# Moving the early up-projection weight prefetch into the late parts of the output projection, with its tile slots

A Trainium2 kernel in Tile, reviewed for correctness before it was run.

## The reference

~~~python
import math
import jax, jax.numpy as jnp
from jax import lax
import numpy as np
D_MODEL = 1024
BATCH = 1
SEQ = 1024
DEPTH = 1
DIFF_HEADS = 4
DIFF_HEAD_DIM = 64
DIFF_VAL_DIM = 2 * DIFF_HEAD_DIM
RET_HEADS = 4
RET_KEY_DIM = 64
RET_VAL_DIM = 128
D_FF = 256 * ((8 * D_MODEL // 3 + 255) // 256)
CONV_WIDTH = 3
Q_BLOCK = 128
RET_CHUNK = 128
NORM_EPS = 1e-6
SUBLN_EPS = 1e-5
SPLIT_SIZES = (
    DIFF_HEADS * DIFF_HEAD_DIM,
    DIFF_HEADS * DIFF_HEAD_DIM,
    DIFF_HEADS * DIFF_HEAD_DIM,
    DIFF_HEADS * DIFF_HEAD_DIM,
    DIFF_HEADS * DIFF_VAL_DIM,
    RET_HEADS * RET_KEY_DIM,
    RET_HEADS * RET_KEY_DIM,
    RET_HEADS * RET_VAL_DIM,
    RET_HEADS * RET_VAL_DIM,
    D_MODEL,
    D_MODEL,
)
D_IN = sum(SPLIT_SIZES)
kernel_name = 'hybrid_diffattn_retention_convffn'
def _rms(x, eps):
    xf = x.astype(jnp.float32)
    return xf * lax.rsqrt(jnp.mean(xf * xf, axis=-1, keepdims=True) + eps)
def rms_norm(x, g, eps=NORM_EPS):
    return (_rms(x, eps) * g.astype(jnp.float32)).astype(x.dtype)
def diff_attention(q1, q2, k1, k2, v, lam):
    B, S, H, d = q1.shape
    dv = v.shape[-1]
    nb = S // Q_BLOCK
    scale = d ** -0.5
    slopes = 2.0 ** (-8.0 * (jnp.arange(H, dtype=jnp.float32) + 1.0) / H)
    tk = jnp.arange(S)
    k1f, k2f, vf = k1.astype(jnp.float32), k2.astype(jnp.float32), v.astype(jnp.float32)
    def block(args):
        q1b, q2b, i = args
        tq = i * Q_BLOCK + jnp.arange(Q_BLOCK)
        dist = (tq[:, None] - tk[None, :]).astype(jnp.float32)
        bias = jnp.where(dist >= 0, -slopes[:, None, None] * dist, -jnp.inf)
        s1 = jnp.einsum('bqhd,bkhd->bhqk', q1b.astype(jnp.float32), k1f) * scale + bias
        s2 = jnp.einsum('bqhd,bkhd->bhqk', q2b.astype(jnp.float32), k2f) * scale + bias
        a = jax.nn.softmax(s1, axis=-1) - lam * jax.nn.softmax(s2, axis=-1)
        return jnp.einsum('bhqk,bkhe->bqhe', a, vf)
    q1b = q1.reshape(B, nb, Q_BLOCK, H, d).transpose(1, 0, 2, 3, 4)
    q2b = q2.reshape(B, nb, Q_BLOCK, H, d).transpose(1, 0, 2, 3, 4)
    out = lax.map(block, (q1b, q2b, jnp.arange(nb)))
    return out.transpose(1, 0, 2, 3, 4).reshape(B, S, H, dv)
def retention(q, k, v):
    B, S, H, dk = q.shape
    dv = v.shape[-1]
    C = RET_CHUNK
    nc = S // C
    gammas = 1.0 - 2.0 ** (-5.0 - jnp.arange(H, dtype=jnp.float32))
    log_g = jnp.log(gammas)
    idx = jnp.arange(C, dtype=jnp.float32)
    rel = idx[:, None] - idx[None, :]
    inner_decay = jnp.where(rel >= 0, jnp.exp(log_g[:, None, None] * jnp.maximum(rel, 0.0)), 0.0)
    q_decay = jnp.exp(log_g[:, None] * (idx + 1.0))[..., None]
    k_decay = jnp.exp(log_g[:, None] * (C - 1.0 - idx))[..., None]
    chunk_decay = jnp.exp(log_g * C)[None, :, None, None]
    def to_chunks(t):
        return t.astype(jnp.float32).reshape(B, nc, C, H, -1).transpose(1, 0, 3, 2, 4)
    qc, kc, vc = to_chunks(q), to_chunks(k) * (dk ** -0.5), to_chunks(v)
    def step(state, inp):
        qi, ki, vi = inp
        scores = jnp.einsum('bhqd,bhkd->bhqk', qi, ki) * inner_decay
        o = jnp.einsum('bhqk,bhke->bhqe', scores, vi) + jnp.einsum('bhqd,bhde->bhqe', qi * q_decay, state)
        state = state * chunk_decay + jnp.einsum('bhkd,bhke->bhde', ki * k_decay, vi)
        return state, o
    s0 = jnp.zeros((B, H, dk, dv), jnp.float32)
    _, o = lax.scan(step, s0, (qc, kc, vc))
    return o.transpose(1, 0, 3, 2, 4).reshape(B, S, H, dv)
def causal_dwconv(u, w, b):
    K = w.shape[0]
    S = u.shape[1]
    up = jnp.pad(u, ((0, 0), (K - 1, 0), (0, 0)))
    y = b + up[:, K - 1:K - 1 + S] * w[K - 1]
    for j in range(K - 1):
        y = y + up[:, j:j + S] * w[j]
    return y
def setup_inputs(seed: int = 0) -> dict:
    key = jax.random.key(seed)
    ks = jax.random.split(key, 20)
    L, D, F = DEPTH, D_MODEL, D_FF
    nrm = lambda k, shape, fan: jax.random.normal(k, shape, jnp.float32) * (fan ** -0.5)
    gain = lambda k, shape: 1.0 + 0.02 * jax.random.normal(k, shape, jnp.float32)
    return {
        'x': jax.random.normal(ks[0], (BATCH, SEQ, D), jnp.float32),
        'g_mix': gain(ks[1], (L, D)),
        'w_in': nrm(ks[2], (L, D, D_IN), D),
        'lam_q1': 0.1 * jax.random.normal(ks[3], (L, DIFF_HEAD_DIM), jnp.float32),
        'lam_k1': 0.1 * jax.random.normal(ks[4], (L, DIFF_HEAD_DIM), jnp.float32),
        'lam_q2': 0.1 * jax.random.normal(ks[5], (L, DIFF_HEAD_DIM), jnp.float32),
        'lam_k2': 0.1 * jax.random.normal(ks[6], (L, DIFF_HEAD_DIM), jnp.float32),
        'g_diff_sub': gain(ks[7], (L, DIFF_VAL_DIM)),
        'w_diff_proj': nrm(ks[8], (L, DIFF_HEADS * DIFF_VAL_DIM, D), DIFF_HEADS * DIFF_VAL_DIM),
        'w_ret_proj': nrm(ks[9], (L, RET_HEADS * RET_VAL_DIM, D), RET_HEADS * RET_VAL_DIM),
        'w_out': nrm(ks[10], (L, D, D), D),
        'g_ffn': gain(ks[11], (L, D)),
        'w_up': nrm(ks[12], (L, D, 2 * F), D),
        'conv_w': nrm(ks[13], (L, CONV_WIDTH, 2 * F), CONV_WIDTH),
        'conv_b': 0.01 * jax.random.normal(ks[14], (L, 2 * F), jnp.float32),
        'w_down': nrm(ks[15], (L, F, D), F),
        'g_final': gain(ks[16], (D,)),
    }
def reference(x, g_mix, w_in, lam_q1, lam_k1, lam_q2, lam_k2, g_diff_sub, w_diff_proj, w_ret_proj,
              w_out, g_ffn, w_up, conv_w, conv_b, w_down, g_final):
    B, S, _ = x.shape
    dt = x.dtype
    split_idx = np.cumsum(SPLIT_SIZES)[:-1].tolist()
    for l in range(DEPTH):
        h = rms_norm(x, g_mix[l])
        proj = h @ w_in[l]
        q1, q2, k1, k2, va, qr, kr, vr, gr, gate_a, gate_r = jnp.split(proj, split_idx, axis=-1)
        lam_init = 0.8 - 0.6 * math.exp(-0.3 * l)
        lam = (jnp.exp(jnp.sum(lam_q1[l].astype(jnp.float32) * lam_k1[l].astype(jnp.float32)))
               - jnp.exp(jnp.sum(lam_q2[l].astype(jnp.float32) * lam_k2[l].astype(jnp.float32))) + lam_init)
        a = diff_attention(q1.reshape(B, S, DIFF_HEADS, DIFF_HEAD_DIM), q2.reshape(B, S, DIFF_HEADS, DIFF_HEAD_DIM),
                           k1.reshape(B, S, DIFF_HEADS, DIFF_HEAD_DIM), k2.reshape(B, S, DIFF_HEADS, DIFF_HEAD_DIM),
                           va.reshape(B, S, DIFF_HEADS, DIFF_VAL_DIM), lam)
        a = (_rms(a, SUBLN_EPS) * g_diff_sub[l].astype(jnp.float32) * (1.0 - lam_init)).reshape(B, S, -1).astype(dt)
        r = retention(qr.reshape(B, S, RET_HEADS, RET_KEY_DIM), kr.reshape(B, S, RET_HEADS, RET_KEY_DIM),
                      vr.reshape(B, S, RET_HEADS, RET_VAL_DIM))
        r = (_rms(r, SUBLN_EPS).reshape(B, S, -1) * jax.nn.silu(gr.astype(jnp.float32))).astype(dt)
        merged = jax.nn.sigmoid(gate_a) * (a @ w_diff_proj[l]) + jax.nn.sigmoid(gate_r) * (r @ w_ret_proj[l])
        x = x + merged @ w_out[l]
        h2 = rms_norm(x, g_ffn[l])
        z = causal_dwconv(h2 @ w_up[l], conv_w[l], conv_b[l])
        zg, zu = jnp.split(z, 2, axis=-1)
        x = x + (jax.nn.silu(zg) * zu) @ w_down[l]
    return rms_norm(x, g_final)
_drawn_inputs = setup_inputs
def setup_inputs(seed=0):
    import zlib
    import numpy as np
    out = dict(_drawn_inputs(seed))
    spreads = {}
    factors = {'lam_q1': 4.679,
     'lam_k1': 3.392,
     'lam_q2': 8.0,
     'g_diff_sub': 6.256,
     'g_ffn': 4.07,
     'conv_b': 8.0,
     'g_final': 2.861}
    for name, (base, spread) in spreads.items():
        noise = np.random.default_rng([zlib.crc32(name.encode()), seed]).standard_normal(out[name].shape)
        drawn = base * np.exp(spread * noise) if base else spread * noise
        out[name] = __import__('jax').numpy.asarray(drawn.astype(out[name].dtype))
    for name, factor in factors.items():
        out[name] = (out[name] * factor).astype(out[name].dtype)
    return out
~~~

## The kernel before

This version deadlocked:

~~~text
DeadlockException: Deadlock detected!
Tile awo6_2_5645 (needed by I-5646, InstActivation from kernel.py::132) is waiting for a slot of tag 'c' of pool 'tp' (bufs=4); all of that tag's slots are held by awo1_2_5560, awo1_3_5578, awo6_0_5603, awo6_1_5624.
Tile raw_zg0e_5511 (needed by I-5512, InstDMACopy from kernel.py::138) is waiting for a slot of tag 'wraw' of pool 'tp' (bufs=2); all of that tag's slots are held by wou1_5465, wou2_5467.
If the tiles on a line above must be live at the same time, raise bufs= for their tag or give some of them another tag.
  line 884, in kernel: nc = build(units, arrays)
  line 878, in build: with tile.TileContext(nc, schedule_with_timeline_sim=True) as tc:
~~~

Parts that the change does not touch are left out, as marked.

~~~python
import math
from contextlib import ExitStack
import numpy as np
import concourse.bass as bass
import concourse.tile as tile
from concourse import mybir
from concourse._compat import with_exitstack
F32 = mybir.dt.float32
F32R = mybir.dt.float32r
AF = mybir.ActivationFunctionType
ALU = mybir.AluOpType
PSUM = bass.MemoryType.PSUM
P = 128
S = 1024
D = 1024
NST = S // P
KB = D // P
NH = 4
HD = 64
DV = 128
DFF = 2816
NF = DFF // P
EPS = 1e-6
SUB_EPS = 1e-5
LAM_INIT = 0.8 - 0.6 * math.exp(0.0)
MASKED = 1e30
ND = NH * HD
GAMMAS = (1.0 - 2.0 ** (-5.0 - np.arange(NH, dtype=np.float32))).astype(np.float32)
LOG_G = np.log(GAMMAS).astype(np.float32)
SLOPES = [2.0 ** (-8.0 * (h + 1.0) / NH) for h in range(NH)]
BUFS = {
    "h0": 8, "h1": 8, "vo": 6, "br": 9, "c": 4, "s": 6, "g": 1, "wraw": 2, "whi": 2, "wlo": 2, "at": 3, "kd": 2, "st": 2,
}
PAR_SUB = 2 * NF * 4
PAR_GAIN = PAR_SUB + 1
PAR_N = PAR_GAIN + 3 * KB
C_ID = 0
C_DT = C_ID + P
C_QD = C_DT + NH * P
C_KD = C_QD + 2 * P
C_ONE = C_KD + NH
C_N = C_ONE + P
O_Q1, O_Q2, O_K1, O_K2 = 0, ND, 2 * ND, 3 * ND
O_VA = 4 * ND
O_QR = O_VA + NH * DV
O_KR = O_QR + ND
O_VR = O_KR + ND
O_GR = O_VR + NH * DV
O_GA = O_GR + NH * DV
O_GT = O_GA + D
# ... lines 51 to 53 left out
def _weights(w_in, w_diff, w_ret, w_out, w_up, w_down):
    units = {}
    out = []
    def add(name, block):
        units[name] = (sum(b.size for b in out), block.shape[1])
        out.append(block)
    def halves(name, w, lo):
        for kh in range(2):
# ... lines 62 to 88 left out
    for f in range(NF):
        add(("zg", f), _unit_columns(w_up, np.arange(f * P, (f + 1) * P)))
        add(("zu", f), _unit_columns(w_up, np.arange(DFF + f * P, DFF + (f + 1) * P)))
    for k in range(NF // 2):
# ... lines 93 to 110 left out
def hybrid_block(ctx: ExitStack, tc: tile.TileContext, units, xT, wall, lams, pars, consts, dist, out):
    nc = tc.nc
    one = ctx.enter_context(tc.tile_pool(name="one", bufs=1))
    tp = ctx.enter_context(tc.tile_pool(name="tp", bufs=2))
    dram = ctx.enter_context(tc.tile_pool(name="dram", bufs=1, space=bass.MemoryType.DRAM))
    small = ctx.enter_context(tc.tile_pool(name="small", bufs=4))
    def t4(tag, name, dt=F32, shape=(P, 1024)):
        return tp.tile(list(shape), dt, tag=tag, name=name, bufs=BUFS[tag])
    cst = one.tile([P, C_N], F32, name="cst")
    par = one.tile([P, PAR_N], F32, name="par")
# ... lines 121 to 123 left out
    eps = one.tile([P, 2], F32, name="eps")
# ... lines 125 to 143 left out
    table = one.tile([P, 1], F32, name="table")
    def weight(name, tag=None, engine=nc.vector, parts=1):
        n = "_".join(map(str, name))
        at, width = units[name]
        raw = t4("wraw", f"raw_{n}")
        if isinstance(tag, list):
            hi, lo = tag
# ... lines 151 to 173 left out
    class Squares:
# ... lines 175 to 185 left out
        def rstd(self, tiny):
            n = (self.cs.stop - self.cs.start) // P
            r = small.tile([P, 4], F32, tag="rst", name=f"rst_{self.name}", bufs=2)[:, :n]
# ... lines 189 to 202 left out
    with ExitStack() as first:
        pp = first.enter_context(tc.tile_pool(name="pp", bufs=2, space=PSUM))
        turn = [0]
        def psum(tags, name):
            turn[0] += 1
            return pp.tile([P, 512], F32, tag=tags[turn[0] % len(tags)], name=name)
# ... lines 209 to 214 left out
        for k in range(KB):
# ... lines 216 to 218 left out
            for c in range(0, S, 512 if k == 0 else S):
# ... lines 220 to 226 left out
                )
            u.append((hi, lo))
            for st in range(NST):
                a = [t[:, st * P : (st + 1) * P] for t in u[k]]
# ... lines 231 to 242 left out
        rst_x = [sq.rstd(psum("r", f"tiny_x{c}")) for c, sq in enumerate(squares)]
        rows = [across(rst_x[c], psum("r", f"row_x{c}"), f"x{c}") for c in range(2)]
        wv = [weight(("va", 1, i)) for i in range(2)]
        for st in range(NST):
# ... lines 247 to 262 left out
        for k in range(KB):
            xt = t4("s", f"xn{k}")
            nc.sync.dma_start(out=xt, in_=xT[k * P : (k + 1) * P, :])
            for c in range(2):
                cs = slice(c * 512, (c + 1) * 512)
                normalize(xt[:, cs], xt[:, cs], k, cs, 0, rows[c], hT, (nc.vector, nc.gpsimd)[c])
        for h in range(NH):
            for c in range(2):
# ... lines 271 to 277 left out
        nlam = one.tile([P, 1], F32, name="nlam")
        lsum = one.tile([P, 2], F32, name="lsum")
# ... lines 280 to 307 left out
        ssq_a = one.tile([P, NST * NH], F32, name="ssq_a")
# ... lines 309 to 329 left out
        def attention(h, qs, ks):
            oa.append(t4("vo", f"oa{h}", shape=(P, NST, DV)))
            for i in (3, 7, 6, 5, 4, 2, 1, 0):
                width = (i + 1) * P
                row = small.tile([P, 9], F32, tag="row", name=f"row{h}_{i}")
                z, rz, mn, ratio = row[:, 0:2], row[:, 2:4], row[:, 4:8], row[:, 8:9]
                ss = []
                for m in range(2):
# ... lines 338 to 353 left out
                    nc.scalar.activation(s[:, :width], s[:, :width], AF.Exp, bias=low_, scale=-1.0, accum_out=z[:, m : m + 1])
                    ss.append(s)
                nc.vector.reciprocal(rz, z)
                nc.vector.scalar_tensor_tensor(ratio, z[:, 0:1], rz[:, 1:2], nlam, op0=ALU.mult, op1=ALU.mult)
# ... lines 358 to 390 left out
        def retention_gate(h):
# ... lines 392 to 395 left out
            gemm(("gr", h), "g", f"gr{h}", silu)
            sgr.append(t)
        qk = queries_keys(0)
        for h in range(NH):
# ... lines 400 to 407 left out
        gd = one.tile([P, 1], F32, name="gd")
        nc.vector.tensor_scalar(gd, par[:, PAR_SUB : PAR_SUB + 1], 1.0 - LAM_INIT, None, op0=ALU.mult)
        def branch(o, ssq, of, nm, tags, finish):
            r = one.tile([P, NST * NH], F32, name=f"rstd_{nm}")
# ... lines 412 to 417 left out
            for h in range(NH):
                hi, lo = (t4(tags[h], f"{nm}{e}{h}", F32R) for e in range(2))
                for c in range(2):
# ... lines 421 to 425 left out
                    finish(h, pt, hi[:, cs], lo[:, cs], cs)
                res.append((hi, lo))
            return res
        def finish_a(h, pt, hi, lo, cs):
# ... lines 430 to 436 left out
        ssq_r = one.tile([P, NST * NH], F32, name="ssq_r")
# ... lines 438 to 440 left out
        for c in range(NST):
            cs = slice(c * P, (c + 1) * P)
            q = qz[:, c % 2]
            for p in range(2):
                for e, rows in ((0, low), (1, top)):
                    nc.gpsimd.tensor_copy(q[rows, p, e, :], rq[p][rows, cs])
            v = vr[c // 2][:, c % 2, :]
            heads = [(h, h // 2, slice((h % 2) * HD, (h % 2 + 1) * HD), slice(h * DV, (h + 1) * DV)) for h in range(NH)]
# ... lines 449 to 455 left out
            po = psum("r", f"por{c}")
            for h, p, rows, hs in heads:
                nc.tensor.matmul(po[:, hs], sc[:, hs], v[:, hs], start=True, stop=c == 0)
                if c:
                    nc.tensor.matmul(po[:, hs], q[:, p, h % 2, :], state[:, p, :], start=False, stop=True)
            if c % 2 == 0:
                orr.append(t4("vo", f"or{c}", shape=(P, 2 * NH, DV)))
            od = orr[c // 2][:, c % 2 * NH : (c % 2 + 1) * NH, :]
            nc.vector.tensor_copy(od.rearrange("p h d -> p (h d)"), po)
# ... lines 465 to 467 left out
            if c + 1 == NST:
                break
            pk = psum("r", f"pk{c}")[:, 0:256]
            for p in range(2):
                nc.tensor.transpose(pk[:, p * P : (p + 1) * P], rk[p][:, cs], ident)
            kd = t4("kd", f"kd{c}", shape=(P, 256))
            nc.vector.tensor_tensor(
                kd.rearrange("p (h d) -> p h d", h=NH), pk.rearrange("p (h d) -> p h d", h=NH),
                kd_c.broadcast_to([P, NH, HD]), op=ALU.mult,
            )
            pu = psum("r", f"pu{c}")
            for p in range(2):
                vs = slice(p * 256, (p + 1) * 256)
                nc.tensor.matmul(pu[:, vs], kd[:, p * P : (p + 1) * P], v[:, vs], start=True, stop=True)
            new = t4("st", f"state{c}", shape=(P, 2, DV))
            for h, p, rows, hs in heads:
                if c:
                    nc.vector.scalar_tensor_tensor(
                        new[rows, p, :], state[rows, p, :], math.exp(float(LOG_G[h]) * P), pu[rows, hs], op0=ALU.mult, op1=ALU.add
                    )
                else:
                    nc.vector.tensor_copy(new[rows, p, :], pu[rows, hs])
            state = new
        for h in range(2, NH):
            retention_gate(h)
        def gated(j, names, b, g):
            gemm((names[0], j), "gx", f"{names[0]}{j}", lambda cs, ps: nc.scalar.activation(g[:, cs], ps, AF.Sigmoid))
            w = weight((names[1], j))
            for c in range(2):
                cs = slice(c * 512, (c + 1) * 512)
                ps = psum("gx", f"ps{names[1]}{j}_{c}")
                channel_major(ps, w, lambda k: b[k], NH, c)
                nc.vector.tensor_tensor(g[:, cs], g[:, cs], ps, op=ALU.mult)
        merged = [t4("br" if j < 5 else "s" if j < 7 else "vo", f"merged{j}") for j in range(KB)]
        for j in range(KB):
            gated(j, ("ga", "pa"), aT, merged[j])
        def finish_r(h, pt, hi, lo, cs):
            y = t4("at", f"y{h}_{cs.start}", shape=(P, 512))
            nc.vector.tensor_tensor(y, pt, sgr[h][:, cs], op=ALU.mult)
            split(y, hi, lo)
        rT = branch(orr, ssq_r, lambda h, st: orr[st // 2][:, st % 2 * NH + h, :], "r", ("c", "c", "br", "br"), finish_r)
        HK = KB // 2
        t12 = []
        for j in (0, 4, 1, 5, 2, 6, 3, 7):
            g = t4("s", f"gr{j}")
            gated(j, ("gt", "pr"), rT, g)
            nc.vector.tensor_tensor(merged[j], merged[j], g, op=ALU.add)
            if j >= HK:
                b11, b12, b22 = merged[j - HK][:, 0:512], merged[j - HK][:, 512:], merged[j][:, 512:]
                t12.append(t4("vo", f"t12_{j - HK}"))
                t1, t2 = t12[-1][:, 0:512], t12[-1][:, 512:]
                nc.vector.tensor_tensor(t1, b12, b11, op=ALU.subtract)
                nc.vector.tensor_tensor(t2, b22, t1, op=ALU.subtract)
                nc.gpsimd.tensor_tensor(b12, b22, b12, op=ALU.subtract)
    pq = ctx.enter_context(tc.tile_pool(name="pq", bufs=4, space=PSUM, reuse_waits="tile"))
    first_half, second_half = slice(0, 512), slice(512, S)
    def bank(tag, name):
        return pq.tile([P, 512], F32, tag=tag, name=name)
    def form(tag, src, name, engine=nc.vector):
        t = t4(tag, name, F32R)
        split(src, t[:, 0:512], t[:, 512:], engine)
        return t
    def part(ps, ws, acts, start, stop, cols=slice(0, 512)):
        n = 3 * len(ws)
        i = 0
        for (w, at), a in zip(ws, acts):
            for x, y in ((0, 0), (0, 512), (512, 0)):
                nc.tensor.matmul(
                    ps[:, cols], w[:, x + at : x + at + P], a[:, y + cols.start : y + cols.stop],
                    start=start and i == 0, stop=stop and i == n - 1, skip_group_check=True,
                )
                i += 1
    def sub(out, a, b, engine=nc.gpsimd):
        engine.tensor_tensor(out, a, b, op=ALU.subtract)
    def plus(out, a, b, engine=nc.gpsimd):
        engine.tensor_tensor(out, a, b, op=ALU.add)
    n_forms = [0]
    def weight_form(src, name, engine=nc.vector):
        n_forms[0] += 1
        return form(("whi", "wlo")[n_forms[0] % 2], src, name, engine)
    class Resident:
        def __init__(self, name, first, second, sums):
            self.name, self.tags, self.sums = name, (first, second), sums
            self.tiles = ({}, {})
            self.s24 = {}
        def load(self, k, q):
            tiles = self.tiles[q % 2]
            if q < 2:
                tiles[k] = t4(self.tags[q][k], f"{self.name}{'uv'[q]}{k}")
            queue.load_unit(tiles[k][:, q // 2 * 512 : q // 2 * 512 + 512], (self.name, k, q))
        def sum2(self, k):
            u, v = (t[k] for t in self.tiles)
            self.s24[k] = t4(self.sums, f"{self.name}s2_{k}", shape=(P, 512))
            sub(self.s24[k], v[:, 512:], u[:, 0:512], nc.vector)
            return self.s24[k]
    class Loaded(Resident):
        def __call__(self, p, k):
            u, v = (t[k] for t in self.tiles)
            if p == 6:
                sub(u[:, 0:512], u[:, 0:512], u[:, 512:], nc.vector)
                return self.sum2(k)
            if p == 5:
                plus(u[:, 512:], u[:, 512:], v[:, 512:], nc.vector)
                return u[:, 512:]
            if p == 3:
                sub(self.s24[k], v[:, 0:512], self.s24[k], nc.vector)
                return self.s24[k]
            return {1: u[:, 0:512], 7: u[:, 0:512], 2: v[:, 0:512], 4: v[:, 512:]}[p]
    class Streamed(Resident):
        def __call__(self, p, k):
            if p == 1:
                self.load(k, 0)
                return self.tiles[0][k][:, 0:512]
            if p == 2:
                self.load(k, 1)
                self.load(k, 2)
                return self.tiles[1][k][:, 0:512]
            u, v = (t[k] for t in self.tiles)
            if p == 6:
                self.load(k, 3)
                sub(u[:, 0:512], u[:, 0:512], u[:, 512:], nc.vector)
                return self.sum2(k)
            if p == 5:
                plus(u[:, 512:], u[:, 512:], v[:, 512:], nc.vector)
                return u[:, 512:]
            if p == 7:
                sub(v[:, 0:512], v[:, 0:512], v[:, 512:], nc.vector)
            if p == 3:
                plus(v[:, 0:512], v[:, 0:512], u[:, 0:512], nc.vector)
            return {7: u[:, 0:512], 3: v[:, 0:512], 4: v[:, 512:]}[p]
    def seven_parts(name, order, n, weights, acts, tag, evict, tails=(), before=(), loads=()):
        a = b = None
        for p in order:
            if p in before:
                before[p]()
            if p == 1:
                a = [bank("a", f"{name}_a{d}") for d in range(4)]
            if p in (2, 5):
                b = [bank("b", f"{name}_b{p}_{d}") for d in range(4)]
            ps = a if p in (1, 6, 7, 4) else b
            n_last, columns = tails[p] if p in tails else (0, [slice(0, 512)])
            ws, las = [], []
            for k in range(n):
                w = weight_form(weights(p, k), f"w{name}{p}_{k}")
                act = form(tag(p, k), acts(p, k), f"a{name}{p}_{k}")
                if k < n - n_last:
                    for d in range(4):
                        part(ps[d], [(w, d * P)], [act], p in (1, 2, 5) and k == 0, k == n - 1)
                else:
                    ws.append(w)
                    las.append(act)
            if p in loads:
                loads[p]()
            for cols in columns:
                for d in range(4):
                    if ws:
                        part(ps[d], [(w, d * P) for w in ws], las, False, True, cols)
                    evict(p, d, ps[d], cols)
    x2, x2_saved = [], []
    def merged_side(p, k):
        b11, b12 = (merged[k][:, c] for c in (first_half, second_half))
        b21, b22 = (merged[k + HK][:, c] for c in (first_half, second_half))
        t1, t2 = t12[k][:, 0:512], t12[k][:, 512:]
        if p == 5:
            sub(t2, b21, t2)
        return {1: b11, 2: b21, 6: t2, 5: t1, 7: b12, 3: b22, 4: t2}[p]
    TARGET = {
        1: (0, first_half, 0), 2: (0, first_half, 1), 6: (0, second_half, 0), 5: (4, second_half, 0),
        7: (4, second_half, 1), 3: (0, second_half, 1), 4: (4, first_half, 1),
    }
    def into(x, squares, complete=None):
        def evict(p, d, ps, cols):
            block, cs, done = TARGET[p]
            y = x[block + d]
            cs = slice(cs.start + cols.start, cs.start + cols.stop)
            plus(y[:, cs], y[:, cs], ps[:, cols], nc.vector)
            if done:
                for sq in squares:
                    if sq.cs.start < cs.stop and cs.start < sq.cs.stop:
                        sq.add(y[:, sq.cs])
                if complete:
                    complete(block + d, cs)
        return evict
    n1, n2 = second_half, first_half
    SIDES = {1: "h1", 2: "br", 5: "br", 6: "h0", 7: "h0", 3: "c", 4: "h1"}
    sides = {}
    def side(p, k, src):
        sides[p, k] = form("br" if (p, k) == (3, HK - 1) else SIDES[p], src, f"f{p}_{k}")
    def normalize_x2(k, cs, row):
        nc.vector.scalar_tensor_tensor(x2[k][:, cs], x2[k][:, cs], gain(1, k), row, op0=ALU.mult, op1=ALU.mult)
    def norm_row(sq):
        r = sq.rstd(bank("b", f"tiny_{sq.name}"))
        return across(r, bank("b", f"row_{sq.name}")[:, : sq.cs.stop - sq.cs.start], sq.name)
    ssum = t4("vo", "ssum2")
    squares = [Squares(ssum, cs, f"f{i}", nc.vector) for i, cs in enumerate((first_half, second_half))]
    AHEAD = 3
    def raw_up(name, f, tag, note=""):
        t = t4(tag, f"raw_{name}{f}{note}")
        queue.load_unit(t, (name, f))
        return t
    rows = {}
    def before_part_2():
        rows[1] = norm_row(squares[1])
        for k in range(HK):
            normalize_x2(k, n1, rows[1])
            side(1, k, x2[k][:, n1])
    def before_part_4():
        for k in range(HK):
            normalize_x2(HK + k, n1, rows[1])
            side(2, k, x2[HK + k][:, n1])
    tc.keep_in_program_order(nc.scalar.activation(table, eps_n, AF.Sqrt))
    wo = Loaded("wo", ["g", "wraw", "wraw", "h0"], ["h0"] * HK, "h0")
    for q in (0, 2, 1, 3):
        for k in range(HK):
            wo.load(k, q)
    for d in range(KB):
        x2.append(t4("h1" if d < HK else "s", f"x2_{d}"))
        x2_saved.append(dram.tile([P, S], F32, name=f"x2_saved{d}"))
        queue.load(x2[d], xT[d * P : (d + 1) * P, :])
    first_raw = [raw_up("zg", f, ("wraw", "wraw", "h0")[f], "e") for f in range(AHEAD)]
    seven_parts(
        "wo", (1, 6, 5, 7, 3, 2, 4), HK, wo, merged_side, lambda p, k: "h0" if p == 1 and k < 2 else "c",
        into(x2, squares, lambda d, cs: nc.sync.dma_start(out=x2_saved[d][:, cs], in_=x2[d][:, cs])),
        tails={p: (2, [slice(0, 512)]) for p in (3, 2, 4)}, before={2: before_part_2, 4: before_part_4},
    )
    cw = par[:, 0 : 8 * NF].rearrange("p (s f c) -> p s f c", s=2, c=4)
    def up_part(ps, p, w, start, stop):
        part(ps, [(w, k * P) for k in range(HK)], [sides[p, k] for k in range(HK)], start, stop)
    def up_first(f, raw, engine=nc.vector):
        a = bank("a", f"up_a{f}")
        z = t4("vo", f"zg_{f}")
        up_part(a, 1, weight_form(raw[:, 0:512], f"wf1_{f}", engine), True, True)
        nc.scalar.activation(z[:, n1], a, AF.Copy)
        return a, z
    def up_second(f, raw, z, engine=nc.vector):
        b = bank("b", f"up_b{f}")
        up_part(b, 2, weight_form(raw[:, 512:], f"wf2_{f}", engine), True, True)
        plus(z[:, n1], z[:, n1], b, nc.vector)
    def up_fifth(f, s1):
        b = bank("b", f"up_c{f}")
        up_part(b, 5, weight_form(s1, f"wf5_{f}"), True, True)
        return b
    def up_rest(f, raw_g, raw_u, a, zg, b=None, before=lambda p: None):
        a11, a12, a21, a22 = raw_g[:, 0:512], raw_g[:, 512:], raw_u[:, 0:512], raw_u[:, 512:]
        engine = nc.gpsimd if b else nc.vector
        sub(a11, a11, a21, engine)
        s2 = t4("at", f"s2_{f}", shape=(P, 512))
        sub(s2, a22, a11, engine)
        plus(a21, a21, a22, engine)
        sub(a12, a12, s2, engine)
        s1, s3, s4 = a21, a11, a12
        before(6)
        up_part(a, 6, weight_form(s2, f"wf6_{f}"), False, True)
        nc.scalar.activation(zg[:, n2], a, AF.Copy)
        if b is None:
            b = up_fifth(f, s1)
        zu = t4("vo", f"zu_{f}")
        nc.scalar.activation(zu[:, n2], b, AF.Copy)
        before(7)
        up_part(a, 7, weight_form(s3, f"wf7_{f}"), False, True)
        plus(zu[:, n2], zu[:, n2], a, nc.vector)
        before(3)
        up_part(b, 3, weight_form(s4, f"wf3_{f}"), False, True)
        plus(zg[:, n2], zg[:, n2], b, nc.vector)
        before(4)
        up_part(a, 4, weight_form(a22, f"wf4_{f}"), False, True)
        nc.scalar.activation(zu[:, n1], a, AF.Copy)
        return zg, zu
    def conv(z, side, f):
        y = t4("s", f"y{side}_{f}")
        t = cw[:, side, f, :]
        nc.scalar.activation(y, z, AF.Identity, bias=t[:, 3:4], scale=t[:, 2:3])
        nc.vector.scalar_tensor_tensor(y[:, 2:], z[:, : S - 2], t[:, 0:1], y[:, 2:], op0=ALU.mult, op1=ALU.add)
        nc.vector.scalar_tensor_tensor(y[:, 1:], z[:, : S - 1], t[:, 1:2], y[:, 1:], op0=ALU.mult, op1=ALU.add)
        return y
    FK = NF // 2
    saved = {}
    def save(p, k, src):
        saved[p, k] = dram.tile([P, 512], F32, name=f"act{p}_{k}")
        nc.sync.dma_start(out=saved[p, k], in_=src)
    even = [None]
    def gate(f, z):
        yg, yu = (conv(z[i], i, f) for i in range(2))
        nc.scalar.activation(yg, yg, AF.Silu)
        nc.vector.tensor_tensor(yg, yg, yu, op=ALU.mult)
        k = f // 2
        if f % 2 == 0:
            even[0] = yg
            save(1, k, yg[:, first_half])
            return
        b11, b12 = even[0][:, first_half], even[0][:, second_half]
        b21, b22 = yg[:, first_half], yg[:, second_half]
        save(2, k, b21)
        save(3, k, b22)
        ta, tb = t4("s", f"ta{k}"), t4("s", f"tb{k}")
        t1, t2, t3, t4n = ta[:, 0:512], ta[:, 512:], tb[:, 0:512], tb[:, 512:]
        sub(t1, b12, b11)
        sub(t2, b22, t1)
        sub(t3, b22, b12)
        sub(t4n, b21, t2)
        for p, t in ((5, t1), (6, t2), (7, t3), (4, t4n)):
            save(p, k, t)
    rows[0] = norm_row(squares[0])
    started = {f: up_first(f, first_raw[f]) for f in range(AHEAD)}
    up_second(0, first_raw[0], started[0][1])
    t1 = []
    for k in range(HK):
        normalize_x2(k, n2, rows[0])
        t1.append(t4("at", f"t1_{k}", shape=(P, 512)))
        sub(t1[k], x2[k][:, n2], x2[k][:, n1], nc.vector)
        side(5, k, t1[k])
        if k < AHEAD - 1:
            up_second(k + 1, first_raw[k + 1], started[k + 1][1])
        normalize_x2(HK + k, n2, rows[0])
        b11, b12, b22 = x2[k][:, n1], x2[k][:, n2], x2[HK + k][:, n2]
        sub(b11, b22, t1[k], nc.vector)
        sub(b12, b22, b12)
    fifth = {}
    for f in range(AHEAD):
        raw = raw_up("zu", f, "c", "e")
        plus(raw[:, 0:512], raw[:, 0:512], raw[:, 512:], nc.vector)
        fifth[f] = up_fifth(f, raw[:, 0:512])
    def other_sides(p):
        for k in range(HK):
            if p == 6:
                side(6, k, x2[k][:, n1])
            if p == 7:
                side(7, k, x2[k][:, n2])
            if p == 3:
                side(3, k, x2[HK + k][:, n2])
            if p == 4:
                t4k = x2[HK + k][:, n1]
                sub(t4k, t4k, x2[k][:, n1])
                side(4, k, t4k)
    z = {}
    for f in range(NF):
        raw_g, raw_u = raw_up("zg", f, "wraw"), raw_up("zu", f, "wraw")
        def before(p):
            if f == 0:
                other_sides(p)
            elif p == 7:
                gate(f - 1, z.pop(f - 1))
        z[f] = up_rest(f, raw_g, raw_u, *started.pop(f), fifth.pop(f, None), before)
        g = f + AHEAD
        if g < NF:
            raw = raw_up("zg", g, ("g", "c")[f % 2], "e")
            started[g] = up_first(g, raw)
            up_second(g, raw, started[g][1])
    gate(NF - 1, z.pop(NF - 1))
    tc.keep_in_program_order(nc.scalar.activation(table, eps_n, AF.Sqrt))
    x3 = []
    def load_x3(blocks):
        def go():
            for d in blocks:
                x3.append(t4("vo" if d < 6 else "s", f"x3_{d}"))
                queue.load(x3[d], x2_saved[d])
        return go
    n_acts = [0]
    def gated_side(p, k):
        tag = ("wraw", "g", "wraw", "c")[n_acts[0] % 4]
        n_acts[0] += 1
        t = t4(tag, f"act{p}_{k}_in")[:, 0:512]
        queue.load(t, saved[p, k])
        return t
    ssum = t4("s", "ssum3")
    columns = [slice(0, 256), slice(256, 512)]
    squares = [Squares(ssum, cs, f"y{i}", nc.vector) for i, cs in enumerate((*columns, second_half))]
    def finish(i):
        cs = squares[i].cs
        n = cs.stop - cs.start
        row = norm_row(squares[i])
        row_sb = t4("at", f"row_y{i}", shape=(P, n))
        nc.scalar.activation(row_sb, row, AF.Copy)
        for d in (4, 0, 5, 1, 6, 2, 7, 3):
            y = x3[d][:, cs]
            if d < 3:
                nc.scalar.activation(y, y, AF.Copy, scale=gain(2, d))
                nc.gpsimd.tensor_tensor(y, y, row_sb, op=ALU.mult)
            else:
                nc.vector.scalar_tensor_tensor(y, y, gain(2, d), row, op0=ALU.mult, op1=ALU.mult)
            nc.sync.dma_start(out=out[d * P : (d + 1) * P, cs], in_=y)
    up = [["h1"] * 4 + ["br"] * 4 + ["h0"] * 3, ["h0"] + ["br"] * 4 + ["h0"] * 4 + ["br", "h1"]]
    seven_parts(
        "wd", (1, 2, 6, 5, 7, 3, 4), FK, Streamed("wd", *up, "h1"), gated_side, lambda p, k: "c", into(x3, squares), tails={4: (3, columns)},
        before={4: lambda: finish(2)}, loads={1: load_x3(range(4)), 5: load_x3(range(4, KB))},
    )
    finish(0)
    finish(1)
def arrange(inputs):
    a = {k: np.asarray(v) for k, v in inputs.items()}
    units, blocks = _weights(a["w_in"][0], a["w_diff_proj"][0], a["w_ret_proj"][0], a["w_out"][0], a["w_up"][0], a["w_down"][0])
    wall = np.concatenate([b.ravel() for b in blocks])
    lams = np.concatenate([a[n].reshape(HD) for n in ("lam_q1", "lam_k1", "lam_q2", "lam_k2")])
    lams = np.ascontiguousarray(np.broadcast_to(lams[None], (P, 4 * HD)))
    taps = np.concatenate([a["conv_w"][0], a["conv_b"]], axis=0)
    taps = taps.reshape(4, 2, NF, P).transpose(3, 1, 2, 0).reshape(P, 8 * NF)
    gains = np.stack([g.reshape(KB, P) for g in (a["g_mix"], a["g_ffn"], a["g_final"])])
    gains = gains.transpose(2, 0, 1).reshape(P, 3 * KB)
    pars = np.ascontiguousarray(np.concatenate([taps, a["g_diff_sub"].reshape(P, 1), gains], axis=1))
    consts, dist = _constants()
    arrays = {
        "x": np.ascontiguousarray(a["x"].reshape(S, D).T), "wall": wall, "lams": lams, "pars": pars,
        "consts": consts, "dist": dist,
    }
    return units, arrays
def build(units, arrays):
    import concourse.bacc as bacc
    nc = bacc.Bacc("TRN2", target_bir_lowering=False, num_devices=1)
    args = [nc.dram_tensor(f"in_{n}", a.shape, mybir.dt.from_np(a.dtype), kind="ExternalInput").ap() for n, a in arrays.items()]
    out = nc.dram_tensor("out_0", (D, S), F32, kind="ExternalOutput").ap()
    with tile.TileContext(nc, schedule_with_timeline_sim=True) as tc:
        hybrid_block(tc, units, *args, out)
    return nc
def kernel(**inputs):
    from concourse.bass_utils import run_bass_kernel_spmd
    units, arrays = arrange(inputs)
    nc = build(units, arrays)
    r = run_bass_kernel_spmd(nc, [{f"in_{n}": a for n, a in arrays.items()}], core_ids=[0])
    return np.ascontiguousarray(r.results[0]["out_0"].T).reshape(1, S, D)
~~~

## The change

The change removes a build deadlock in the seven-product output projection. Previously the first three raw up-projection weight tiles were requested before the projection began, so the first two queued for `wraw` slots that the projection's own resident weights still held. Their loads are now issued from `before_part_2`, after parts 1, 6, 5, 7 and 3, when the resident first-half weights are no longer needed. They still arrive before `up_first` consumes them.

~~~diff
--- before.py
+++ after.py
@@ -664,10 +664,12 @@
     def raw_up(name, f, tag, note=""):
         t = t4(tag, f"raw_{name}{f}{note}")
         queue.load_unit(t, (name, f))
         return t
-    rows = {}
+    rows, first_raw = {}, []
     def before_part_2():
+        for f in range(AHEAD):
+            first_raw.append(raw_up("zg", f, ("wraw", "wraw", "h0")[f], "e"))
         rows[1] = norm_row(squares[1])
         for k in range(HK):
             normalize_x2(k, n1, rows[1])
             side(1, k, x2[k][:, n1])
@@ -683,9 +685,8 @@
     for d in range(KB):
         x2.append(t4("h1" if d < HK else "s", f"x2_{d}"))
         x2_saved.append(dram.tile([P, S], F32, name=f"x2_saved{d}"))
         queue.load(x2[d], xT[d * P : (d + 1) * P, :])
-    first_raw = [raw_up("zg", f, ("wraw", "wraw", "h0")[f], "e") for f in range(AHEAD)]
     seven_parts(
         "wo", (1, 6, 5, 7, 3, 2, 4), HK, wo, merged_side, lambda p, k: "h0" if p == 1 and k < 2 else "c",
         into(x2, squares, lambda d, cs: nc.sync.dma_start(out=x2_saved[d][:, cs], in_=x2[d][:, cs])),
         tails={p: (2, [slice(0, 512)]) for p in (3, 2, 4)}, before={2: before_part_2, 4: before_part_4},
~~~

## The check

The check is the build for the chip, then a run in the instruction-level simulator with its race detector on. The run must end, and the outputs must be finite and agree with the reference within bounds. The ways it can end:

A. it passes
B. a data race: two accesses to the same memory (SBUF, PSUM or DRAM) that nothing orders, a PSUM bank conflict among them
C. a semaphore race: a wait that different increments can meet, or an increment or clear that is not ordered with a wait and can change what the wait sees
D. deadlock or hang: instructions wait on each other for ever, whether the build finds the cycle, the simulator stops, or the run times out
E. NaN or inf turns up in an output or on the way
F. wrong values: finite, but they differ from the reference by more than the check allows
G. a read of memory that was never written or still holds another tile's data, or an access out of bounds
H. the build refuses the kernel: no space, an operand or instruction that the hardware rules do not allow, or a check of the builder such as low-precision accumulation
I. the chip stops the program with an error

## The review, before the run

**What the old report says.** `raw_zg0e` waited for `wraw`, held by `wou1` and `wou2`. Behind it in code order came `raw_zg2e` with tag `h0`. Tiles of one tag are first written in code order, so `awo1_0` and `awo1_1`, which also use `h0`, could not be written before `raw_zg2e`. Part 1's matmuls therefore never started. `awo1_2` and `awo1_3` stayed in `c`, and `awo6_2` starved.

**The move itself.** With order `(1, 6, 5, 7, 3, 2, 4)`, `Loaded` last uses the u tiles in part 7 (`7: u[:, 0:512]`). At part 2, `wou1` and `wou2` can be released, so both `wraw` requests can be met. `first_raw` is filled in `before_part_2` before `started = {f: up_first(f, first_raw[f]) ...}` reads it in Python. Names, shapes and unit keys are unchanged.

**Tag `h0`, 8 slots: the place that deserves the least trust.** The old stall came before part 6 could allocate here, so this count was never exercised. In `Loaded("wo", ["g", "wraw", "wraw", "h0"], ["h0"] * HK, "h0")`, with HK = 4:
- `wou3` takes 1 slot. It is read by parts 5 and 7 as well as 1 and 6.
- `wov0` to `wov3` take 4. They are live until `4: v[:, 512:]`, the last part.
- `awo1_0` and `awo1_1` take 2, returned after part 1's matmuls.
- `wos2_0` to `wos2_3` take 4. They are written in part 6 by `sum2`, and read again in part 3 by `sub(self.s24[k], v[:, 0:512], self.s24[k], nc.vector)`.

After part 1, five resident weights remain. Part 6 adds one sum per k: `wos2_0` makes 6, `wos2_1` 7, `wos2_2` 8. `wos2_3` needs a ninth slot. Its 512-column shape does not help, because every tile of a tag takes a whole slot.

**Can any holder leave first?** `wou3` is released only after weight forms `wwo5_3` and `wwo7_3`. `n_forms` alternates `whi` and `wlo`, and `wwo6_3`, `wwo5_3` and `wwo7_3` are forms 8, 12 and 16, all `whi`. Their first writes keep code order, so both later forms wait for `wwo6_3`, whose source is `wos2_3`.

`wos2_0` to `wos2_2` wait for part 3, and the v tiles for part 4. Those forms also come later in the same tag queues. The part 6 eviction, and part 7's accumulation into the same `a` banks, need the k = 3 matmuls too. The cycle is `wos2_3` → slot of `wou3` → `wwo7_3` → `wwo6_3` → `wos2_3`. Reordering other ready work cannot break it. Removing `raw_zg2e` from the early `h0` queue relieves one request but leaves nine live tiles for eight slots.

**Other points.**
- `c`: four slots rotate as each k's matmuls finish. This is safe unless something else stalls.
- `g`: `wou0` is its only projection tile; the next `g` use is in the up phase.
- `s`: `merged[5]`, `merged[6]` and `x2[4..7]` make exactly six during the projection.
- `br`: five merged tiles plus four `rT` tiles make nine; the `rT` tiles are finished before `side(2, ...)` reuses their slots.
- PSUM: four `a` and four `b` banks of 512 fp32 fill eight banks, and the `first` pool has been closed by then.
- `norm_row` takes `b` banks in `before_part_2` after part 3's evictions and before part 2 allocates its four.
- Races: no manual semaphores appear in the shown code, and Tile orders accesses to tiles and saved DRAM tiles.
- Numerics: the part formulas are untouched by the diff, and no new uninitialised read appears.

The build should stop with `wos2_3` waiting on `h0`, all eight slots held by `wou3`, `wov0` to `wov3` and `wos2_0` to `wos2_2`. Giving `wou3` or one sum tile another home would remove this cycle.

Chances: A 4%, B 1%, C 0.5%, D 91%, E 0.5%, F 1%, G 0.5%, H 1%, I 0.5%.

Forecast: D

## The result

The version deadlocked.

~~~text
DeadlockException: Deadlock detected!
Tile raw_zg0e_5953 (needed by I-5954, InstDMACopy from kernel.py::138) is waiting for a slot of tag 'wraw' of pool 'tp' (bufs=2); all of that tag's slots are held by wou1_5465, wou2_5467.
Tile wos2_3_5655 (needed by I-5656, InstTensorTensor from kernel.py::541) is waiting for a slot of tag 'h0' of pool 'tp' (bufs=8); all of that tag's slots are held by wos2_0_5592, wos2_1_5613, wos2_2_5634, wou3_5469, wov0_5475, wov1_5477, wov2_5479, wov3_5481.
Tile awo7_0_5770 (needed by I-5771, InstActivation from kernel.py::132) is waiting for a slot of tag 'c' of pool 'tp' (bufs=4); all of that tag's slots are held by awo5_1_5708, awo5_2_5728, awo5_3_5748, awo6_3_5660.
Tile wwo7_2_5803 (needed by I-5804, InstActivation from kernel.py::132) is waiting for a slot of tag 'wlo' of pool 'tp' (bufs=2); all of that tag's slots are held by wwo5_2_5724, wwo7_0_5767.
If the tiles on a line above must be live at the same time, raise bufs= for their tag or give some of them another tag.
  line 885, in kernel: nc = build(units, arrays)
  line 879, in build: with tile.TileContext(nc, schedule_with_timeline_sim=True) as tc:
~~~

## The repair

A later version passed the same check. Against the failing version:

~~~diff
--- before.py
+++ after.py
@@ -551,19 +551,21 @@
             self.tiles = ({}, {})
             self.s24 = {}
         def load(self, k, q):
             tiles = self.tiles[q % 2]
             if q < 2:
                 tiles[k] = t4(self.tags[q][k], f"{self.name}{'uv'[q]}{k}")
             queue.load_unit(tiles[k][:, q // 2 * 512 : q // 2 * 512 + 512], (self.name, k, q))
         def sum2(self, k):
             u, v = (t[k] for t in self.tiles)
-            self.s24[k] = t4(self.sums, f"{self.name}s2_{k}", shape=(P, 512))
+            if k % 2 == 0:
+                self.pair = t4(self.sums, f"{self.name}s2_{k}")
+            self.s24[k] = self.pair[:, k % 2 * 512 : k % 2 * 512 + 512]
             sub(self.s24[k], v[:, 512:], u[:, 0:512], nc.vector)
             return self.s24[k]
     class Loaded(Resident):
         def __call__(self, p, k):
             u, v = (t[k] for t in self.tiles)
             if p == 6:
                 sub(u[:, 0:512], u[:, 0:512], u[:, 512:], nc.vector)
                 return self.sum2(k)
             if p == 5:
~~~

## Why

**The count.** The fault is the number of tiles tag `h0` must hold through part 6 of the output projection. `BUFS` gives it 8 slots. `Loaded("wo", ["g", "wraw", "wraw", "h0"], ["h0"] * HK, "h0")` puts `wou3`, `wov0` to `wov3` and all four sums there: 1 + 4 + 4 = 9. Each sum is half width, `shape=(P, 512)`, yet the message counts each as a full slot.

**Code order.** The load loop writes `wou3` and the four v tiles before part 1. Part 6 then writes `wos2_0`, `wos2_1`, `wos2_2` and `wos2_3` in turn. Every read that would free a holder comes after `wos2_3`:
- `wou3` is last read in part 7, by `7: u[:, 0:512]`;
- the sums are last used in part 3, by the weight form that follows `sub(self.s24[k], v[:, 0:512], self.s24[k], nc.vector)`;
- the v tiles are last read in part 4, by `4: v[:, 512:]`.

So `wos2_3`, the later tile, waits for eight earlier ones. The tool lists exactly those eight.

**Why nothing leaves early.** `weight_form` alternates tags. `wwo6_3` is form 8, and forms 10, 12, 14 and 16 (`wwo5_1`, `wwo5_3`, `wwo7_1`, `wwo7_3`) share its tag `whi`. They are first written in code order, so `wwo7_3`, which would let `wou3` go, stays behind `wwo6_3`. That form reads `wos2_3`. The cycle is closed.

**The other three lines are consequences.**
- `wwo7_2` (form 15, `wlo`) comes after its holders `wwo5_2` and `wwo7_0`. Part 5's k = 2 matmuls follow k = 1 in the same accumulation, and `wwo5_1` is stuck behind `wwo6_3`. `wwo7_0` needs `awo7_0`.
- `awo7_0` comes after its holders `awo6_3` and `awo5_1` to `awo5_3`. `awo6_3` lacks `wwo6_3`, and the part 5 tiles sit behind `wwo5_1`.
- `raw_zg0e`, now in `before_part_2`, comes after `wou1` and `wou2` and after their last reads in part 7. Those reads are `wwo7_1` and `wwo7_2`, both stuck.

**What the change under review did.** It let the build get further. In the first report `awo1_2` and `awo1_3` still held `c`, so part 1 had not finished. Here no part 1 tile is among the listed holders. The overcommitment of `h0` was already present in the earlier version.

**The repair.** `sum2` now allocates one full-width `self.pair` when `k % 2 == 0` and gives each k one half. Four sums take 2 slots, so part 6 needs 5 + 2 = 7 of 8 once `awo1_0` and `awo1_1` are released. The allocation and the `self.s24[k] = self.pair[...]` line do the work. They remove the excess demand, so this is a cure; nothing in the check was loosened.

`Streamed` inherits `sum2`, but there a sum is only the source of its part 6 weight form and part 3 never reads it. Its sums rotate through `h1` and were not this fault. With `FK` = 11 its last pair uses one half.

The repair leaves the moved prefetch in place.

**Not settled.** Pairing with the prefetch in its old position was not run, so whether the move is also needed is unproven. How the stalled `raw_zg0e` kept part 1 from finishing in the first report cannot be settled without the `queue` code, which is left out. Raising `bufs` for `h0` was not run, and whether SBUF has room for it is not shown.

## On a chip

No program reaches the chip, because the exception is raised at `with tile.TileContext(...)` in `build`. If such waits were ever emitted, the engines in the cycle would be expected to hang: the Trainium skill's "Debugging Trainium Hangs" lists an unsatisfiable set of dependencies as a cause of hangs. The build failure rests on the tool message; the hang was not run.

## The review in hindsight

The review was right. The step that decided it was counting `h0` by lifetime through part 6 instead of stopping at the moved prefetch: "`wos2_0` makes 6, `wos2_1` 7, `wos2_2` 8. `wos2_3` needs a ninth slot." It then checked whether any holder could leave first, by numbering the weight forms and finding 8, 12 and 16 all on `whi`. The tool named the same waiter and the same eight holders.

One step was firmer than the evidence. The review explained the old stall by `raw_zg2e` coming "Behind it in code order" after `raw_zg0e`, although the two have different tags. Code order within a tag does not link `wraw` to `h0`. The link may come from how `queue` issues its loads, but that code is left out. The new report fits the account, since part 1 now completes, but does not prove it. The forecast did not depend on this step.

The suggested fixes, another home for `wou3` or for one sum, were not run. The repair packed the sums in pairs instead, which needs no other tag.

## What to carry to other kernels

When a change removes one slot deadlock, recount the peak of live tiles for every tag over the code the build can now reach; the first report showed nothing of the `h0` overcommitment that stopped the second build. Count each tile from first write to last access, and count a half-width tile as a whole slot of its tag. Then ask whether any holder's last access can run before the waiter, following the code order of the other tags that access needs. Where two half-width tiles have nearly the same lifetime, one full tile can hold both.
